# Sharing the weight splitting of the stick-breaking section between Scalar, Vector and GpSimd

A Trainium2 kernel in raw Bass, reviewed for correctness before it was run.

## The reference

~~~python
import math
import jax
import jax.numpy as jnp
from jax import lax
import numpy as np
import jax, jax.numpy as jnp
D_MODEL = 1024
BATCH = 1
SEQ = 1024
DEPTH = 1
MIX_WIDTH = D_MODEL
PLE_DIM = 256
DA_WIDTH = MIX_WIDTH // 2
DA_HEADS = 4
DA_V_DIM = DA_WIDTH // DA_HEADS
DA_HEAD_DIM = DA_V_DIM // 2
ROT_DIM = DA_HEAD_DIM // 4
ROPE_THETA = 500000.0
Q_BLOCK = 128
HG_WIDTH = MIX_WIDTH - DA_WIDTH
HG_HEADS = 4
HG_KEY_DIM = HG_WIDTH // HG_HEADS
HG_VAL_DIM = HG_WIDTH // HG_HEADS
CHUNK = 64
D_FF = 2816
CONV_WIDTH = 3
EPS = 1e-6
IN_SPLIT_SIZES = (
    DA_HEADS * 2 * DA_HEAD_DIM,
    DA_HEADS * 2 * DA_HEAD_DIM,
    DA_HEADS * DA_V_DIM,
    HG_HEADS * HG_KEY_DIM,
    HG_HEADS * HG_KEY_DIM,
    HG_HEADS * HG_KEY_DIM,
    HG_HEADS * HG_VAL_DIM,
    HG_HEADS * HG_VAL_DIM,
)
IN_COLS = sum(IN_SPLIT_SIZES)
IN_SPLIT_POINTS = tuple(int(c) for c in np.cumsum(IN_SPLIT_SIZES)[:-1])
def rmsnorm(x, g, eps=EPS):
    xf = x.astype(jnp.float32)
    y = xf * lax.rsqrt(jnp.mean(xf * xf, axis=-1, keepdims=True) + eps)
    return (y * g.astype(jnp.float32)).astype(x.dtype)
def partial_rotary(t, positions):
    half = ROT_DIM // 2
    inv_freq = ROPE_THETA ** (-jnp.arange(half, dtype=jnp.float32) / half)
    ang = positions.astype(jnp.float32)[..., None] * inv_freq
    cos = jnp.cos(ang)[:, :, None, None, :]
    sin = jnp.sin(ang)[:, :, None, None, :]
    tr = t[..., :ROT_DIM].astype(jnp.float32)
    x1, x2 = tr[..., :half], tr[..., half:]
    rot = jnp.concatenate([x1 * cos - x2 * sin, x2 * cos + x1 * sin], axis=-1)
    return jnp.concatenate([rot.astype(t.dtype), t[..., ROT_DIM:]], axis=-1)
def diff_attention(q, k, v, lam_q1, lam_k1, lam_q2, lam_k2, subln_g, lambda_init):
    B, S = q.shape[0], q.shape[1]
    f32 = jnp.float32
    lam = (jnp.exp(jnp.sum(lam_q1.astype(f32) * lam_k1.astype(f32)))
           - jnp.exp(jnp.sum(lam_q2.astype(f32) * lam_k2.astype(f32))) + lambda_init)
    scale = DA_HEAD_DIM ** -0.5
    qb = (q * scale).reshape(B, S // Q_BLOCK, Q_BLOCK, DA_HEADS, 2, DA_HEAD_DIM)
    qb = qb.transpose(1, 0, 2, 3, 4, 5)
    def block(qblk):
        s = jnp.einsum('bqhmd,bkhmd->bhmqk', qblk, k, preferred_element_type=f32)
        a = jax.nn.softmax(s, axis=-1)
        w = a[:, :, 0] - lam * a[:, :, 1]
        return jnp.einsum('bhqk,bkhe->bqhe', w.astype(v.dtype), v)
    o = lax.map(block, qb)
    o = o.transpose(1, 0, 2, 3, 4).reshape(B, S, DA_HEADS, DA_V_DIM)
    o = rmsnorm(o, subln_g) * (1.0 - lambda_init)
    return o.reshape(B, S, DA_HEADS * DA_V_DIM)
def _to_chunks(t):
    z, b, s, h, e = t.shape
    return t.reshape(z, b, s // CHUNK, CHUNK, h, e).transpose(2, 0, 1, 4, 3, 5)
def hgrn2_bidirectional(q, zf, zb, v, g, lb_gamma, norm_g, layer):
    B, S = q.shape[0], q.shape[1]
    f32 = jnp.float32
    H, dk, dv = HG_HEADS, HG_KEY_DIM, HG_VAL_DIM
    lb_all = jnp.cumsum(jax.nn.softmax(lb_gamma.astype(f32), axis=1), axis=1)
    lb = lb_all[:, layer].reshape(2, 1, 1, H, dk)
    q4 = q.reshape(B, S, H, dk).astype(f32)
    v4 = v.reshape(B, S, H, dv).astype(f32)
    z = jnp.stack([zf.reshape(B, S, H, dk), zb.reshape(B, S, H, dk)[:, ::-1]], 0).astype(f32)
    log_f = jnp.log(lb + (1.0 - lb) * jax.nn.sigmoid(z))
    k_in = (1.0 - lb) * jax.nn.sigmoid(-z)
    qd = jnp.stack([q4, q4[:, ::-1]], 0)
    vd = jnp.stack([v4, v4[:, ::-1]], 0)
    xs = (_to_chunks(qd), _to_chunks(k_in), _to_chunks(vd), _to_chunks(log_f))
    tri = jnp.tril(jnp.ones((CHUNK, CHUNK), dtype=bool))[:, :, None]
    def step(state, inp):
        qc, kc, vc, gc = inp
        bcum = jnp.cumsum(gc, axis=-2)
        b_last = bcum[..., -1:, :]
        o_inter = jnp.einsum('zbhtk,zbhkv->zbhtv', qc * jnp.exp(bcum), state)
        diff = bcum[..., :, None, :] - bcum[..., None, :, :]
        decay = jnp.exp(jnp.where(tri, diff, -jnp.inf))
        attn = jnp.einsum('zbhtk,zbhtsk->zbhts', qc, decay * kc[..., None, :, :])
        o_intra = jnp.einsum('zbhts,zbhsv->zbhtv', attn, vc)
        k_dec = kc * jnp.exp(b_last - bcum)
        new_state = (jnp.exp(b_last[..., 0, :])[..., None] * state
                     + jnp.einsum('zbhsk,zbhsv->zbhkv', k_dec, vc))
        return new_state, o_inter + o_intra
    state0 = jnp.zeros((2, B, H, dk, dv), f32)
    _, ys = lax.scan(step, state0, xs)
    ys = ys.transpose(1, 2, 0, 4, 3, 5).reshape(2, B, S, H, dv)
    o = ys[0] + ys[1][:, ::-1]
    o = rmsnorm(o, norm_g) * jax.nn.silu(g.reshape(B, S, H, dv).astype(f32))
    return o.reshape(B, S, H * dv).astype(q.dtype)
def conv_glu(h, w_gate, w_up, conv_w, conv_b, w_down):
    S = h.shape[1]
    a = h @ w_gate
    u = h @ w_up
    pad = CONV_WIDTH // 2
    ap = jnp.pad(a, ((0, 0), (pad, pad), (0, 0)))
    c = conv_b
    for j in range(CONV_WIDTH):
        c = c + ap[:, j:j + S] * conv_w[j]
    return (jax.nn.gelu(c, approximate=False) * u) @ w_down
def first_inputs(seed: int = 0) -> dict:
    key = jax.random.key(seed)
    ks = jax.random.split(key, 24)
    f32 = jnp.float32
    def nrm(k, shape, scale):
        return jax.random.normal(k, shape, f32) * scale
    def gain(k, shape):
        return 1.0 + 0.05 * jax.random.normal(k, shape, f32)
    x = nrm(ks[0], (BATCH, SEQ, D_MODEL), 1.0)
    p = nrm(ks[1], (DEPTH, BATCH, SEQ, PLE_DIM), 1.0)
    offsets = jax.random.randint(ks[2], (BATCH, 1), 0, 1024, dtype=jnp.int32)
    positions = offsets + jnp.arange(SEQ, dtype=jnp.int32)[None, :]
    return {
        "x": x,
        "p": p,
        "positions": positions,
        "norm_mix_g": gain(ks[3], (DEPTH, D_MODEL)),
        "w_in": nrm(ks[4], (DEPTH, D_MODEL, IN_COLS), D_MODEL ** -0.5),
        "lam_q1": nrm(ks[5], (DEPTH, DA_HEAD_DIM), 0.1),
        "lam_k1": nrm(ks[6], (DEPTH, DA_HEAD_DIM), 0.1),
        "lam_q2": nrm(ks[7], (DEPTH, DA_HEAD_DIM), 0.1),
        "lam_k2": nrm(ks[8], (DEPTH, DA_HEAD_DIM), 0.1),
        "da_subln_g": gain(ks[9], (DEPTH, DA_V_DIM)),
        "hg_lb_gamma": gain(ks[10], (2, DEPTH + 1, HG_HEADS * HG_KEY_DIM)),
        "hg_norm_g": gain(ks[11], (DEPTH, HG_VAL_DIM)),
        "w_out": nrm(ks[12], (DEPTH, MIX_WIDTH, D_MODEL), MIX_WIDTH ** -0.5),
        "norm_ffn_g": gain(ks[13], (DEPTH, D_MODEL)),
        "w_ffn_gate": nrm(ks[14], (DEPTH, D_MODEL, D_FF), D_MODEL ** -0.5),
        "w_ffn_up": nrm(ks[15], (DEPTH, D_MODEL, D_FF), D_MODEL ** -0.5),
        "ffn_conv_w": nrm(ks[16], (DEPTH, CONV_WIDTH, D_FF), CONV_WIDTH ** -0.5),
        "ffn_conv_b": nrm(ks[17], (DEPTH, D_FF), 0.02),
        "w_ffn_down": nrm(ks[18], (DEPTH, D_FF, D_MODEL), D_FF ** -0.5),
        "norm_ple_g": gain(ks[19], (DEPTH, D_MODEL)),
        "w_ple": nrm(ks[20], (DEPTH, PLE_DIM, D_MODEL), PLE_DIM ** -0.5),
        "w_ple_gate": nrm(ks[21], (DEPTH, D_MODEL, D_MODEL), D_MODEL ** -0.5),
        "final_norm_g": gain(ks[22], (D_MODEL,)),
    }
def first_block(x, p, positions, norm_mix_g, w_in, lam_q1, lam_k1, lam_q2, lam_k2,
              da_subln_g, hg_lb_gamma, hg_norm_g, w_out, norm_ffn_g, w_ffn_gate,
              w_ffn_up, ffn_conv_w, ffn_conv_b, w_ffn_down, norm_ple_g, w_ple,
              w_ple_gate, final_norm_g):
    B, S = x.shape[0], x.shape[1]
    for i in range(DEPTH):
        h = rmsnorm(x, norm_mix_g[i])
        proj = h @ w_in[i]
        da_q, da_k, da_v, hg_q, hg_zf, hg_zb, hg_v, hg_g = jnp.split(proj, IN_SPLIT_POINTS, axis=-1)
        da_q = partial_rotary(da_q.reshape(B, S, DA_HEADS, 2, DA_HEAD_DIM), positions)
        da_k = partial_rotary(da_k.reshape(B, S, DA_HEADS, 2, DA_HEAD_DIM), positions)
        da_v = da_v.reshape(B, S, DA_HEADS, DA_V_DIM)
        lambda_init = 0.8 - 0.6 * math.exp(-0.3 * i)
        o_da = diff_attention(da_q, da_k, da_v, lam_q1[i], lam_k1[i], lam_q2[i], lam_k2[i],
                              da_subln_g[i], lambda_init)
        o_hg = hgrn2_bidirectional(hg_q, hg_zf, hg_zb, hg_v, hg_g, hg_lb_gamma, hg_norm_g[i], i)
        x = x + jnp.concatenate([o_da, o_hg], axis=-1) @ w_out[i]
        x = x + conv_glu(rmsnorm(x, norm_ffn_g[i]), w_ffn_gate[i], w_ffn_up[i],
                         ffn_conv_w[i], ffn_conv_b[i], w_ffn_down[i])
        gate = jax.nn.sigmoid(rmsnorm(x, norm_ple_g[i]) @ w_ple_gate[i])
        x = x + (p[i] @ w_ple[i]) * gate
    return rmsnorm(x, final_norm_g)
HEAD_DIM = 64
CONV_HEADS = 4
ATTN_HEADS = 8
SGU_HEADS = 4
CONV_W = CONV_HEADS * HEAD_DIM
ATTN_W = ATTN_HEADS * HEAD_DIM
SGU_W = SGU_HEADS * HEAD_DIM
D_MIX = CONV_W + ATTN_W + SGU_W
D_IN_PROJ = 3 * CONV_W + 3 * ATTN_W + 2 * SGU_W
CHUNK_2 = 128
D_FF_2 = 4 * D_MODEL
def rms_norm(x, g):
    xf = x.astype(jnp.float32)
    y = xf * lax.rsqrt(jnp.mean(xf * xf, axis=-1, keepdims=True) + EPS)
    return (y * g.astype(jnp.float32)).astype(x.dtype)
def short_conv(x, w):
    s = x.shape[1]
    xp = jnp.pad(x, ((0, 0), (CONV_WIDTH - 1, 0), (0, 0)))
    out = w[0] * xp[:, 0:s]
    for j in range(1, CONV_WIDTH):
        out = out + w[j] * xp[:, j:j + s]
    return out
def stick_breaking_attention(q, k, v):
    s_len = q.shape[1]
    scale = HEAD_DIM ** -0.5
    outs = []
    for qb in range(s_len // Q_BLOCK):
        start = qb * Q_BLOCK
        end = start + Q_BLOCK
        qi = q[:, start:end].astype(jnp.float32)
        kj = k[:, :end].astype(jnp.float32)
        vj = v[:, :end].astype(jnp.float32)
        z = jnp.einsum('bqhd,bkhd->bhqk', qi, kj) * scale
        t_pos = start + jnp.arange(Q_BLOCK)[:, None]
        s_pos = jnp.arange(end)[None, :]
        causal = s_pos < t_pos
        log_beta = jax.nn.log_sigmoid(z)
        log_rem = jnp.where(causal, jax.nn.log_sigmoid(-z), 0.0)
        suffix = lax.cumsum(log_rem, axis=3, reverse=True) - log_rem
        weights = jnp.where(causal, jnp.exp(log_beta + suffix), 0.0)
        o = jnp.einsum('bhqk,bkhd->bqhd', weights, vj)
        outs.append(o.astype(v.dtype))
    return jnp.concatenate(outs, axis=1)
def spatial_gating(u, v, g_v, w_s, b_s):
    bsz, s_len, _ = u.shape
    v = v.reshape(bsz, s_len, SGU_HEADS, HEAD_DIM)
    v = rms_norm(v, g_v.reshape(SGU_HEADS, HEAD_DIM))
    v = v.reshape(bsz, s_len // CHUNK_2, CHUNK_2, SGU_HEADS, HEAD_DIM)
    mask = jnp.tril(jnp.ones((CHUNK_2, CHUNK_2), dtype=w_s.dtype))
    w = w_s * mask
    sv = jnp.einsum('gts,bcsge->bctge', w, v) + b_s.T[:, :, None]
    return u * sv.reshape(bsz, s_len, SGU_W)
def second_inputs(seed: int = 0) -> dict:
    key = jax.random.key(seed)
    ks = jax.random.split(key, 17)
    def nrm(k, shape, scale):
        return jax.random.normal(k, shape, jnp.float32) * scale
    def gain(k, shape):
        return 1.0 + 0.05 * jax.random.normal(k, shape, jnp.float32)
    return {
        "x": nrm(ks[0], (BATCH, SEQ, D_MODEL), 1.0),
        "p": nrm(ks[1], (DEPTH, BATCH, SEQ, PLE_DIM), 1.0),
        "norm1_g": gain(ks[2], (DEPTH, D_MODEL)),
        "w_in": nrm(ks[3], (DEPTH, D_MODEL, D_IN_PROJ), D_MODEL ** -0.5),
        "conv_w": nrm(ks[4], (DEPTH, CONV_WIDTH, CONV_W), CONV_WIDTH ** -0.5),
        "q_norm_g": gain(ks[5], (DEPTH, HEAD_DIM)),
        "k_norm_g": gain(ks[6], (DEPTH, HEAD_DIM)),
        "sgu_norm_g": gain(ks[7], (DEPTH, SGU_W)),
        "sgu_w": nrm(ks[8], (DEPTH, SGU_HEADS, CHUNK_2, CHUNK_2), CHUNK_2 ** -0.5),
        "sgu_b": gain(ks[9], (DEPTH, SGU_HEADS, CHUNK_2)),
        "w_out": nrm(ks[10], (DEPTH, D_MIX, D_MODEL), D_MIX ** -0.5),
        "norm2_g": gain(ks[11], (DEPTH, D_MODEL)),
        "w_ff1": nrm(ks[12], (DEPTH, D_MODEL, D_FF_2), D_MODEL ** -0.5),
        "w_ff2": nrm(ks[13], (DEPTH, D_FF_2, D_MODEL), D_FF_2 ** -0.5),
        "norm3_g": gain(ks[14], (DEPTH, D_MODEL)),
        "w_ple_gate": nrm(ks[15], (DEPTH, D_MODEL, D_MODEL), D_MODEL ** -0.5),
        "w_ple_proj": nrm(ks[16], (DEPTH, PLE_DIM, D_MODEL), PLE_DIM ** -0.5),
    }
def second_block(x, p, norm1_g, w_in, conv_w, q_norm_g, k_norm_g, sgu_norm_g, sgu_w, sgu_b,
              w_out, norm2_g, w_ff1, w_ff2, norm3_g, w_ple_gate, w_ple_proj):
    bsz, s_len, _ = x.shape
    split_idx = list(np.cumsum([CONV_W, CONV_W, CONV_W, ATTN_W, ATTN_W, ATTN_W, SGU_W]))
    h = x
    for i in range(DEPTH):
        hn = rms_norm(h, norm1_g[i])
        proj = hn @ w_in[i]
        a_b, a_c, a_h, q, k, v, c_u, c_v = jnp.split(proj, split_idx, axis=-1)
        y_a = a_b * short_conv(a_c * a_h, conv_w[i])
        q = rms_norm(q.reshape(bsz, s_len, ATTN_HEADS, HEAD_DIM), q_norm_g[i])
        k = rms_norm(k.reshape(bsz, s_len, ATTN_HEADS, HEAD_DIM), k_norm_g[i])
        v = v.reshape(bsz, s_len, ATTN_HEADS, HEAD_DIM)
        y_b = stick_breaking_attention(q, k, v).reshape(bsz, s_len, ATTN_W)
        y_c = spatial_gating(jax.nn.gelu(c_u, approximate=False),
                             jax.nn.gelu(c_v, approximate=False),
                             sgu_norm_g[i], sgu_w[i], sgu_b[i])
        h = h + jnp.concatenate([y_a, y_b, y_c], axis=-1) @ w_out[i]
        f = jnp.square(jax.nn.relu(rms_norm(h, norm2_g[i]) @ w_ff1[i]))
        h = h + f @ w_ff2[i]
        gate = jax.nn.sigmoid(rms_norm(h, norm3_g[i]) @ w_ple_gate[i])
        h = h + gate * (p[i] @ w_ple_proj[i])
    return h
def setup_inputs(seed=0):
    out = dict(first_inputs(seed))
    for name, value in second_inputs(seed + 1).items():
        if name != "x":
            out[name + "_2"] = value
    return out
def reference(
    x, p, positions, norm_mix_g, w_in, lam_q1, lam_k1, lam_q2, lam_k2, da_subln_g, hg_lb_gamma,
    hg_norm_g, w_out, norm_ffn_g, w_ffn_gate, w_ffn_up, ffn_conv_w, ffn_conv_b, w_ffn_down,
    norm_ple_g, w_ple, w_ple_gate, final_norm_g, p_2, norm1_g_2, w_in_2, conv_w_2, q_norm_g_2,
    k_norm_g_2, sgu_norm_g_2, sgu_w_2, sgu_b_2, w_out_2, norm2_g_2, w_ff1_2, w_ff2_2, norm3_g_2,
    w_ple_gate_2, w_ple_proj_2,
):
    x = first_block(
        x, p, positions, norm_mix_g, w_in, lam_q1, lam_k1, lam_q2, lam_k2, da_subln_g,
        hg_lb_gamma, hg_norm_g, w_out, norm_ffn_g, w_ffn_gate, w_ffn_up, ffn_conv_w, ffn_conv_b,
        w_ffn_down, norm_ple_g, w_ple, w_ple_gate, final_norm_g,
    )
    return second_block(
        x, p_2, norm1_g_2, w_in_2, conv_w_2, q_norm_g_2, k_norm_g_2, sgu_norm_g_2, sgu_w_2,
        sgu_b_2, w_out_2, norm2_g_2, w_ff1_2, w_ff2_2, norm3_g_2, w_ple_gate_2, w_ple_proj_2,
    )
_drawn_inputs = setup_inputs
def setup_inputs(seed=0):
    import zlib
    import numpy as np
    out = dict(_drawn_inputs(seed))
    spreads = {}
    factors = {'lam_q1': 64.0,
     'hg_lb_gamma': 3.104,
     'ffn_conv_b': 5.149,
     'norm_ple_g': 6.537,
     'q_norm_g_2': 5.144,
     'k_norm_g_2': 7.132,
     'sgu_norm_g_2': 6.376,
     'sgu_b_2': 4.696,
     'norm3_g_2': 36.358}
    for name, (base, spread) in spreads.items():
        noise = np.random.default_rng([zlib.crc32(name.encode()), seed]).standard_normal(out[name].shape)
        drawn = base * np.exp(spread * noise) if base else spread * noise
        out[name] = jnp.asarray(drawn.astype(out[name].dtype))
    for name, factor in factors.items():
        out[name] = (out[name] * factor).astype(out[name].dtype)
    return out
~~~

## The kernel before

This version passed the check below.

Parts that the change does not touch are left out, as marked.

~~~python
import itertools
from contextlib import ExitStack
import numpy as np
import concourse.bass as bass
from concourse import mybir
F32 = mybir.dt.float32
F32R = mybir.dt.float32r
I32 = mybir.dt.int32
ALU = mybir.AluOpType
ACT = mybir.ActivationFunctionType
AX_X = mybir.AxisListType.X
P = 128
T = 1024
HALF = 512
KT = 8
FT = 22
FT2 = 32
PT = 2
NB = 2
G1 = FT // NB
G2 = FT2 // NB
NE = 2
HEADS = 4
LEVELS = 7
EPS = 1e-6
SBUF_BASE = 16512
LAMBDA_INIT = 0.2
TWO_PI = 2.0 * np.pi
VEC = {}
# ... lines 30 to 37 left out
NVEC = _at
DER = {}
# ... lines 40 to 44 left out
NDER = _at
U_DA = 0
U_HG = U_DA + 3 * HEADS
U_OUT = U_HG + 5 * HEADS
U_OUTH = U_OUT + KT
U_PLE = U_OUTH + KT
U_SB = U_PLE + KT
U_CV = U_SB + 3 * HEADS
U_SV = U_CV + 3
U_CV1 = U_SV + 2
U_SU = U_CV1 + 3
U_OUT2 = U_SU + 2
U_PLE2 = U_OUT2 + KT
U_END = U_PLE2 + KT
N_MIX = 0
N_DA = 1
N_HG = N_DA + HEADS
N_FFN = N_HG + HEADS
N_PLE = N_FFN + 1
N_FIN = N_PLE + 1
N_1 = N_FIN + 1
N_QK = N_1 + 1
N_SG = N_QK + HEADS
N_2 = N_SG + 1
N_3 = N_2 + 1
SPREAD = tuple(range(N_DA, N_HG + HEADS - 1))
SPREAD_QK = tuple(range(N_QK + 1, N_QK + HEADS))
def bc_no(n):
    return n + 1 - len([m for m in SPREAD + SPREAD_QK if m <= n])
F_MIX = 0
# ... lines 75 to 78 left out
B_OF = ("T4", "T1", "T3", "B11", "T2", "B21", "B22")
BANK = (0, 1, 2, 3, 4, 3, 4)
BANK_FIRST = (0, 4, 1, 6, 5, 6, 5)
PRE = 5
COMB = {"T4": 0, "T1": 1, "T3": 2, "T2": 3}
KORD = (0, 4, 1, 5, 2, 6, 3, 7)
KPAIR = KT // 2
SQ_POOL = (0, 6)
T_USED = (3, 6, 8, 10)
# ... lines 88 to 137 left out
DUE = ((E_S3, E_A11), (E_A22, E_S1))
FF1 = Plan(0, G1, 2, 0, 0, 0, 0, (1, 3, 0, 2), (2, 3, 0, 1), 19)
FF2 = Plan(1, G2, 1, FF1.entries, FF1.full, FF1.n_pairs, G1, (0, 2, 1, 3), (0, 1, 2, 3), 13)
MAGIC = 1.5 * 2.0**23
_c2 = np.floor((TWO_PI - 6.28125) * 2.0**20) / 2.0**20
TURN = (6.28125, float(_c2), float(np.float32(TWO_PI - 6.28125 - _c2)))
def half_no(u, hf):
    return 2 * u + hf + 1
SEGS = [seg for j in range(KT) for seg in
        ([(j, HALF * (j // 4), P * (j % 4 + 1), True)] + ([(j, 0, HALF, False)] if j >= 4 else []))]
NSEG = len(SEGS)
# ... lines 149 to 189 left out
S_SUM = 13
def bass_two_blocks(nc, io):
    ctx = ExitStack()
    with ctx:
# ... lines 194 to 196 left out
        def sem(name):
            return ctx.enter_context(nc.semaphore(name))
        KB = 1024
# ... lines 200 to 209 left out
        TMP = 188 * KB
# ... lines 211 to 214 left out
        CST = TMP + 8256 + 8192
# ... lines 216 to 218 left out
        VEC_END = CST + 928 + (4 * NVEC + 31) // 32 * 32
        der = at("der", NDER, VEC_END)
        SM_END = VEC_END + (4 * NDER + 31) // 32 * 32
# ... lines 222 to 342 left out
        ps = ctx.enter_context(nc.psum_tensor("ps", [P, 8, HALF], F32))
        def banks(a, n=2):
            return ps[:, a:a + n, :].rearrange("p a b -> p (a b)")
        x_back = nc.dram_tensor("x_back", (P, KT, T), F32, kind="Internal").ap()
        qk_factors = nc.dram_tensor("qk_factors", (HEADS - 1, 4, 4, T // 4), F32, kind="Internal").ap()
        factors = nc.dram_tensor("factors", (len(SPREAD), KT, P), F32, kind="Internal").ap()
        rope = nc.dram_tensor("rope", (3, 8, T), F32, kind="Internal").ap()
# ... lines 350 to 480 left out
        def _(sp_):
            sp_.dma_start(vec[:, :], io["vec"]).then_inc(vec_in, 16)
            for k in range(KT):
                sp_.dma_start(x[:, k, :], io["x"][:, k, :]).then_inc(x_in[k], 16)
                if k < 2:
                    sp_.dma_start(w_raw[:, k, :], io["w_mix"][k]).then_inc(w_in[k], 16)
                elif k == 2:
                    sp_.dma_start(posi[:, :], io["pos"]).then_inc(pos_in, 16)
# ... lines 489 to 491 left out
            def load_mix(u):
                sp_.wait_ge(w_split, u - 1)
                sp_.dma_start(w_raw[:, u % 2, :], io["w_mix"][u]).then_inc(w_in[u % 2], 16)
            for u in range(2, 4):
                load_mix(u)
# ... lines 497 to 545 left out
            def weights(name, u0, n, cols=(T, T), first=0, skip=0):
                src = io[name]
                def load(i, s, u):
                    sp_.wait_ge(w_split, u - 1)
                    sp_.dma_start(w_raw[:, s, 0:cols[s]],
                                  src[bass.ds(2 * i + s + skip, 1), :, 0:cols[s]].rearrange("u p n -> (u p) n")
                                  ).then_inc(w_in[s], 16)
                with sp_.Fori(first, n // 2, 1) as i:
                    for s in range(2):
                        load(i, s, u0 + 2 * i + s)
            def load_quarter(ff, name, q, i):
                n = ff.pair0 + q
                if q == 0 and i % 2 and ff.turn == 0:
                    sp_.wait_ge(w_split, U_OUT)
                elif q == 0:
                    sp_.wait_ge(w_split, (U_PLE, U_PLE2)[ff.turn] - 1 + i // 2)
                elif i == 0 and ff.begins(q - 1):
                    sp_.wait_ge(e_lo, ff.down_entry((q - 1) // ff.pairs - 1, 3) + 1)
# ... lines 564 to 580 left out
            for k in range(2 * KT):
                u = U_OUT + k
                sp_.wait_ge(w_split, u - 1)
                sp_.dma_start(w_raw[:, u % 2, 0:HALF], io["w_out"][k]).then_inc(w_in[u % 2], 16)
                if k == 0:
                    spread_factors(N_HG + HEADS - 2)
                if k == 1:
                    sp_.wait_ge(acc_full, half_no(U_OUT - 1, 1))
                    for j in range(KT):
                        sp_.dma_start(xpart[j][:, :], io["x"][:, KORD[j], :]).then_inc(x_in[j], 16)
# ... lines 591 to 621 left out
            def feed_forward_weights(ff, first, second, p_name, emb_name, u0):
# ... lines 623 to 646 left out
                for u in range(u0, u0 + 2):
                    sp_.wait_ge(e_lo, (ff.emb_entry(1, 1) if u > u0 else ff.down_entry(ff.groups - 1, 3)) + 1)
                    sp_.dma_start(w_raw[:, u % 2, :], io[emb_name][NE + u - u0]).then_inc(w_in[u % 2], 16)
            feed_forward_weights(FF1, "w_gu", "w_dn", "p", "w_ple", U_PLE)
            weights("w_ple", U_PLE, KT, first=1, skip=NE)
            def spread_qk_factors(p):
# ... lines 653 to 656 left out
                for t in range(2):
                    for hh in range(2):
                        src = qk_factors[p - 1, :, 2 * t + hh, :].rearrange("(o r) c -> o r c", o=1)
                        sp_.dma_start(spread_qk[64 * hh:64 * hh + 64, t, :].rearrange("p (r c) -> p r c", r=4),
                                      src.to_broadcast([64, 4, T // 4])).then_inc(qk_fac_in, 16)
            for u in range(U_SB, U_OUT2):
                p, t = divmod(u - U_SB, 3)
                if t == 2 and 2 <= p <= HEADS:
                    spread_qk_factors(p - 1)
                sp_.wait_ge(w_split, u - 1)
                sp_.dma_start(w_raw[:, u % 2, :], io["w_mix2"][u - U_SB]).then_inc(w_in[u % 2], 16)
            weights("w_out2", U_OUT2, KT)
            feed_forward_weights(FF2, "w_f1", "w_f2", "p2", "w_ple2", U_PLE2)
# ... lines 670 to 672 left out
        def _(pool):
            pool.memset(der[:, DER["zero"]:DER["zero"] + 1], 0.0).then_inc(der_ready, 1)
            pool.wait_ge(der_ready, 1)
            zero = der[:, DER["zero"]:DER["zero"] + 1]
            pool.memset(sinm[:, :], 0.0).then_inc(cs_clear, 1)
            pool.memset(cosm[:, :], 1.0).then_inc(cs_clear, 1)
            for m in range(2):
                pool.memset(dqz[m][:, :].bitcast(F32), 0.0).then_inc(z_clear, 1)
            def split(u0, n, cols=(T, T)):
                def one_unit(u, s, turn, high_there, calm=None):
                    if not high_there:
                        if calm:
                            pool.wait_ge(w_ready, calm[0])
                        pool.wait_ge(w_in[s], 16 * (turn + 1))
                        pool.wait_ge(acc_full, half_no(u - 2, 1))
                        nc.gpsimd.tensor_tensor(w_hi[:, s, 0:cols[s]], w_raw[:, s, 0:cols[s]],
                                                zero.to_broadcast([P, cols[s]]), ALU.add).then_inc(w_hi_done, 1)
                    pool.wait_ge(w_hi_done, u + 1)
                    if calm:
                        pool.wait_ge(w_ready, calm[1])
                    nc.gpsimd.tensor_tensor(w_lo[:, s, 0:cols[s]], w_raw[:, s, 0:cols[s]],
                                            w_hi[:, s, 0:cols[s]].bitcast(F32), ALU.subtract).then_inc(w_split, 1)
                if u0 == 0:
                    for s in range(2):
                        one_unit(s, s, 0, True)
                    with pool.Fori(1, n // 2, 1) as i:
                        for s in range(2):
                            one_unit(2 * i + s, s, i, False)
                    for u in range(n, U_HG + 5):
                        one_unit(u, u % 2, u // 2, False, da_calm(u))
                else:
                    with pool.Fori(0, n // 2, 1) as i:
                        for s in range(2):
                            one_unit(u0 + 2 * i + s, s, u0 // 2 + i, False)
            def sums_of_squares(q, k):
                pool.wait_ge(sq_ready, q + k + 1)
                if k:
                    pool.wait_ge(ss_ready, q + k)
                else:
                    pool.wait_ge(ss_zero, {Q_FFN: 1, Q_PLE: 2, Q_2: 3, Q_3: 4}[q])
                nc.gpsimd.tensor_tensor(ss[:, :], ss[:, :], sq[:, k % 2, 0:T], ALU.add).then_inc(ss_ready, 1)
            def lows_and_sums(ff, u0, cols, q):
                for u in range(u0, u0 + KT):
                    s = u % 2
                    pool.wait_ge(w_hi_done, u + 1)
                    nc.gpsimd.tensor_tensor(w_lo[:, s, 0:cols], w_raw[:, s, 0:cols],
                                            w_hi[:, s, 0:cols].bitcast(F32), ALU.subtract).then_inc(w_split, 1)
                    if ff.turn == 0 and u == u0 + 1:
                        low(ff, ff.entry(0, E_A22), quarter[3])
                    if u0 + 2 <= u < u0 + 2 + SQ_POOL[ff.turn]:
                        sums_of_squares(q, u - u0 - 2)
            def low(ff, e, src):
                r = ff.place(e)
                pool.wait_ge(e_hi_done, e + 1)
                nc.gpsimd.tensor_tensor(ring(w_lo, r), src, ring(w_hi, r).bitcast(F32),
                                        ALU.subtract).then_inc(e_lo, 1)
            def feed_forward(ff, q1, u0):
                tt = nc.gpsimd.tensor_tensor
                def unit_low(u):
                    pool.wait_ge(w_hi_done, u + 1)
                    tt(w_lo[:, u % 2, :], w_raw[:, u % 2, :], w_hi[:, u % 2, :].bitcast(F32),
                       ALU.subtract).then_inc(w_split, 1)
                def embedding_low(k):
                    pool.wait_ge(p_hi, 2 * ff.turn + k + 1)
                    tt(e_lo_[k][:, :], p_raw[k][:, :], e_hi[:, k, :].bitcast(F32), ALU.subtract).then_inc(p_lo, 1)
                def chunk_lows(g):
                    for c in range(4):
                        low(ff, ff.down_entry(g, c), quarter[0] if c % 2 else chunk[:, :])
                for q in range(ff.n_pairs):
                    n = ff.pair0 + q
                    for i in (3, 2):
                        pool.wait_ge(quarter_in[i], 16 * (n + 2 * ff.turn + 1))
                    if n:
                        pool.wait_ge(e_lo, (ff.entry(q - 1, E_S4) if q else FF1.entry(FF1.n_pairs - 1, E_S4)) + 1)
                    tt(asum[:, :], quarter[2], quarter[3], ALU.add).then_inc(s_ready, 1)
                    if q or ff.turn:
                        low(ff, ff.entry(q, E_A22), quarter[3])
                    pool.wait_ge(quarter_in[0], 16 * first_loads(ff, q))
                    pool.wait_ge(s_ready, 4 * n + 1)
                    tt(quarter[2], quarter[0], quarter[2], ALU.subtract).then_inc(s_ready, 1)
                    low(ff, ff.entry(q, E_S1), asum[:, :])
                    low(ff, ff.entry(q, E_S3), quarter[2])
                    low(ff, ff.entry(q, E_A11), quarter[0])
                    pool.wait_ge(e_lo, ff.entry(q, E_S1) + 1)
                    tt(asum[:, :], asum[:, :], quarter[0], ALU.subtract).then_inc(s_ready, 1)
                    low(ff, ff.entry(q, E_S2), asum[:, :])
                    if ff.begins(q):
                        chunk_lows(q // ff.pairs - 1)
                    if q:
                        low(ff, ff.entry(q, E_A12), quarter[1])
                    pool.wait_ge(quarter_in[1], 16 * (n + 1))
                    pool.wait_ge(e_lo, ff.entry(q, E_S2) + 1)
                    tt(asum[:, :], quarter[1], asum[:, :], ALU.subtract).then_inc(s_ready, 1)
                    if q == 0:
                        low(ff, ff.entry(q, E_A12), quarter[1])
                    low(ff, ff.entry(q, E_S4), asum[:, :])
                low(ff, ff.emb_entry(0, 0), quarter[2])
                embedding_low(0)
                low(ff, ff.emb_entry(0, 1), quarter[3])
                embedding_low(1)
                chunk_lows(ff.groups - 1)
                for k in range(KT):
                    if k in (0, 2):
                        low(ff, ff.emb_entry(1, k // 2), quarter[2 + k // 2])
                    if k == 6:
                        unit_low(u0)
                    sums_of_squares(q1, k)
                unit_low(u0 + 1)
            split(U_DA, 6)
            pool.wait_ge(w_split, U_OUT)
            split(U_OUT, KT, (HALF, HALF))
            lows_and_sums(FF1, U_OUTH, HALF, Q_FFN)
            feed_forward(FF1, Q_PLE, U_PLE)
            split(U_PLE + 2, U_OUT2 - U_PLE - 2)
            lows_and_sums(FF2, U_OUT2, T, Q_2)
            feed_forward(FF2, Q_3, U_PLE2)
            split(U_PLE2 + 2, KT - 2)
        @block.tensor
        def _(pe):
            mm = nc.tensor.matmul
            def k_step(u, hf, k, s, hi, lo, nk, bank=None, free=None):
                bank = hf if bank is None else bank
                if k == 0 and hf == 0:
                    pe.wait_ge(w_split, u + 1)
                if k == 0 and free is not None:
                    pe.wait_ge(acc_free, free)
                elif k == 0 and bank == hf and not (isinstance(u, int) and half_no(u, hf) <= 2):
                    pe.wait_ge(acc_free, half_no(u, hf) - 2)
                cols = slice(hf * HALF, hf * HALF + HALF)
                wh, wl = w_hi[:, s, k * P:(k + 1) * P], w_lo[:, s, k * P:(k + 1) * P]
                mm(ps[:, bank, :], wh, hi[:, k, cols], start=(k == 0), stop=False)
                mm(ps[:, bank, :], wh, lo[:, k, cols], start=False, stop=False)
                last = mm(ps[:, bank, :], wl, hi[:, k, cols], start=False, stop=(k == nk - 1))
                if k == nk - 1:
                    last.then_inc(acc_full, 1)
                return last
            def gemm_half(u, hf, s, hi, lo, nk, wait_k=None, first=0, end=None):
                for k in range(first, nk if end is None else end):
                    if wait_k:
                        wait_k(k)
                    k_step(u, hf, k, s, hi, lo, nk)
            def fill(slot):
                for u, hf, k in slot:
                    k_step(u, hf, k, u % 2, a_hi, a_lo, KT)
            def fill_out(slot):
                for u, hf, k in slot:
                    if u == U_OUT and hf == 0:
# ... lines 820 to 823 left out
                    if k == 0:
                        if hf == 0:
                            pe.wait_ge(w_split, u + 1)
                        pe.wait_ge(acc_free, half_no(u, hf) - (4 if 0 < j < 7 else 2))
                    out = ps[:, out_bank(j, hf), :]
# ... lines 829 to 833 left out
                    if k == HEADS - 1:
                        last.then_inc(acc_full, 1)
            def gated_half(u, hf, k):
                if k == 0 and hf == 0:
                    pe.wait_ge(w_split, u + 1)
                if k == 0:
                    pe.wait_ge(acc_free, half_no(u, hf) - (4 if u > U_OUTH else 2))
# ... lines 841 to 846 left out
                if k == HEADS - 1:
                    last.then_inc(acc_full, 1)
            def gemm(u, s, hi, lo, nk, wait_k=None):
                gemm_half(u, 0, s, hi, lo, nk, wait_k)
# ... lines 851 to 1235 left out
            for k in range(4, KT):
                k_step(U_SB + 2, 0, k, 0, a_hi, a_lo, KT, 4)
            pe.wait_ge(acc_free, half_no(U_SB, 1))
            row_bcast(N_FIN, 2, hsm[:, 0:P])
            def logits(p, n):
# ... lines 1241 to 1377 left out
        def _(dve):
# ... lines 1379 to 1402 left out
            def prep(q, k, gain, xk, h):
                dve.wait_ge(h_hi, h + k + 1)
                stt(a_lo[:, k, :], xk, gain, a_hi[:, k, :].bitcast(F32), ALU.mult,
                    ALU.subtract).then_inc(h_lo, 1)
                dve.wait_ge(sq_ready, q + k + 1)
                if q + k:
# ... lines 1409 to 1451 left out
            def products():
# ... lines 1453 to 1458 left out
                step(tt(dcol("g0", 0, 8), col("gamma0", 0, 8), dcol("lb", 0, 8), ALU.subtract))
                tt(dcol("g1", 0, 8), col("gamma1", 0, 8), dcol("lb", 0, 8), ALU.subtract).then_inc(g_ready, 1)
            def bounds():
                dve.wait_ge(lam_exp, 1)
# ... lines 1463 to 1475 left out
            for k in range(KT):
                dve.wait_ge(x_in[k], 16)
                dve.wait_ge(h_hi, k + 1)
                stt(a_lo[:, k, :], x[:, k, :], col("norm_mix", k), a_hi[:, k, :].bitcast(F32), ALU.mult,
                    ALU.subtract).then_inc(h_lo, 1)
                if k:
                    first_sum(k - 1)
# ... lines 1483 to 1596 left out
            def mix_low(k, lo, hi):
                dve.wait_ge(f_hi, F_MIX + k + 1)
                tt(lo[:, :], mix[:, k, :], hi[:, :].bitcast(F32), ALU.subtract).then_inc(f_lo, 1)
            def add_part(slot):
                for u, hf in finished(slot, HEADS):
                    k, c = u - U_OUT, slice(hf * HALF, (hf + 1) * HALF)
                    dve.wait_ge(acc_full, half_no(u, hf))
                    dve.wait_ge(x_in[k], 32)
                    tt(xpart[k][:, c], ps[:, out_bank(k, hf), :], xpart[k][:, c], ALU.add).then_inc(acc_free, 1)
            def weights_low(u):
                dve.wait_ge(w_hi_done, u + 1)
                tt(w_lo[:, u % 2, :], w_raw[:, u % 2, :], w_hi[:, u % 2, :].bitcast(F32),
                   ALU.subtract).then_inc(w_split, 1)
            for h in range(HEADS):
                u = U_HG + 5 * h
# ... lines 1612 to 1657 left out
                if h + 1 < HEADS:
                    if h == 0:
                        dve.wait_ge(w_split, U_HG + 5)
                    weights_low(u + 5)
                leave_half(u + 4, 0, hg[:, :])
# ... lines 1663 to 1738 left out
            def rest(k):
                dve.wait_ge(f_hi, F_MIX2 + k + 1)
                tt(b_lo[:, k, :], mix[:, k, :], b_hi[:, k, :].bitcast(F32), ALU.subtract).then_inc(f_lo, 1)
            def add_to_x(u, k, old=None, bank=0):
                for hf in range(2):
                    c = slice(hf * HALF, (hf + 1) * HALF)
                    dve.wait_ge(acc_full, half_no(u, hf))
                    tt(x[:, k, c], ps[:, bank + hf, :], x[:, k, c] if old is None else old[:, c],
                       ALU.add).then_inc(acc_free, 1)
            def staged(of, jj, gain):
# ... lines 1749 to 1755 left out
                step(stt(t3, b[:, HALF:T], g4, t3, ALU.mult, ALU.subtract))
                stt(t4, b[:, 0:HALF], g4, t2, ALU.mult, ALU.subtract).then_inc(t_stage, 1)
            def lows(of, which, jj, gain):
                k = jj
                t0 = 3 * (KPAIR * which + jj)
                dve.wait_ge(t_hi, t0 + 1)
                stt(of.first[jj][1][:, :], x[:, k, 0:HALF], col(gain, k), of.first[jj][0][:, :].bitcast(F32),
                    ALU.mult, ALU.subtract).then_inc(t_lo, 1)
                if jj < 2:
                    lower_low(of, which, jj, gain)
                dve.wait_ge(t_hi, t0 + 3)
                tt(of.comb[jj][1][:, :, :], of.stage[jj][:, :, :], of.comb[jj][0][:, :, :].bitcast(F32),
                   ALU.subtract).then_inc(t_lo, 1)
            def lower_low(of, which, jj, gain):
                k4 = jj + KPAIR
                dve.wait_ge(t_hi, 3 * (KPAIR * which + jj) + 2)
                stt(of.lower[jj][1][:, :], x[:, k4, :], col(gain, k4), of.lower[jj][0][:, :].bitcast(F32),
                    ALU.mult, ALU.subtract).then_inc(t_lo, 1)
            def late_sums(turn, q, first, end):
                for n in range(first, end):
# ... lines 1776 to 1815 left out
            def last_down(ff, h, gain):
                g = ff.groups - 1
                def low(k):
                    dve.wait_ge(h_hi, h + k + 1)
                    stt(a_lo[:, k, :], x[:, k, :], col(gain, k), a_hi[:, k, :].bitcast(F32), ALU.mult,
                        ALU.subtract).then_inc(h_lo, 1)
                dve.wait_ge(hid_lo, NB * (ff.group0 + g) + NB)
                nc.vector.memset(ss[:, :], 0.0).then_inc(ss_zero, 1)
# ... lines 1824 to 1831 left out
            def lower_row(ff, q, first, second, between=(lambda n: None)):
# ... lines 1833 to 1842 left out
                between(1)
                tt(second, second, ps[:, bk[E_S1], :], ALU.subtract).then_inc(f_read, 1)
                tt(uv[:, 1, :], uv[:, 0, :], ps[:, bk[E_S1], :], ALU.subtract).then_inc(f_read, 1)
                between(2)
                dve.wait_ge(f_read, n + 5)
            def hidden_low(of, n, k, src):
                dve.wait_ge(hid_hi, n + 1)
                tt(of.hidden[1][k][:, :], src, of.hidden[0][k][:, :].bitcast(F32), ALU.subtract).then_inc(hid_lo, 1)
            def adds(ff, q):
                due = iter(range(2 * KT if ff.begins(q) else 0))
# ... lines 1853 to 1910 left out
            def final_low(k):
                dve.wait_ge(h_hi, H_1 + k + 1)
                stt(a_lo[:, k, :], x[:, k, :], dcol("fin_n1", k), a_hi[:, k, :].bitcast(F32), ALU.mult,
                    ALU.subtract).then_inc(h_lo, 1)
            def add_squares(k):
                dve.wait_ge(sq_ready, Q_1 + k + 1)
# ... lines 1917 to 1978 left out
                s = NSEG * p + n
                a = sa[:, 2 * (s % 2) + hh, 0:w]
                dve.wait_ge(sa_done, 2 * s + hh + 1)
                if masked:
                    step(tt(a[:, w - P:w], a[:, w - P:w], ctri[:, :], ALU.mult))
                dve.wait_ge(scanned, 2 * s + hh + 1)
                if s >= 2:
                    dve.wait_ge(sw_tr, 2 * (s - 2) + hh + 1)
                top = T if masked else T - SEGS[n - 1][2]
                tt(sw[:, 2 * (s % 2) + hh, 0:w], a, srem[:, hh, top - w + 1:top + 1],
                   ALU.mult).then_inc(sw_ready, 1)
            step(nc.vector.memset(srem[:, :, T:T + 1], 1.0))
            dve.wait_ge(tri_in, 32)
            leave_half(U_SB + 2, 0, sv[:, :], 4)
            head_inverse(N_QK)
            dve.wait_ge(st_bc, bc_no(N_QK))
            for t, gain in enumerate((dcol("qn"), col("kn"))):
                stt(sk[0][:, t, :], sk[0][:, t, :], gain, banks(4 - 2 * t), ALU.mult, ALU.mult).then_inc(qk2_ready, 1)
            leave_half(U_SB + 2, 1, sv[:, :])
            dve.wait_ge(x_out, 16 * KT)
            for p in range(HEADS):
                slots = sb_slots(p)
                u_next = sb_fill(p)[0]
                if p + 1 < HEADS:
                    next_ = [sk[(p + 1) % 2][:, 0, :], sk[(p + 1) % 2][:, 1, :], sv[:, :]]
                else:
                    next_ = [cc[:, j, :] for j in range(3)]
                for n in range(NSEG + 1):
                    if n < NSEG:
                        remains(p, n, 0)
                        remains(p, n, 1)
                        weights(p, n, 0)
                        weights(p, n, 1)
                    if p + 1 < HEADS:
                        if n == S_SUM // 2:
                            head_mean(N_QK + p + 1, 1)
                        elif n == S_SUM // 2 + 1:
                            head_factor(N_QK + p + 1)
                    evict(slots[2 * n] + slots[2 * n + 1], u_next, next_)
                    if p + 1 < HEADS and n == NSEG - 2:
                        dve.wait_ge(qk_fac_in, 64 * (p + 1))
                        for t, gain in enumerate((dcol("qn"), col("kn"))):
                            stt(sk[(p + 1) % 2][:, t, :], sk[(p + 1) % 2][:, t, :], gain, spread_qk[:, t, :],
                                ALU.mult, ALU.mult).then_inc(qk2_ready, 1)
            def short_conv(j):
                dve.wait_ge(acc_free, half_no((U_CV1 if j else U_CV) + 2, 1))
                step(tt(cp[:, 2:T + 2], cc[:, 0, :], cc[:, 1, :], ALU.mult))
                step(ts(cc[:, 0, :], cp[:, 0:T], col("conv2_w0", j), None, ALU.mult))
                step(stt(cc[:, 0, :], cp[:, 1:T + 1], col("conv2_w1", j), cc[:, 0, :], ALU.mult, ALU.add))
                step(stt(cc[:, 0, :], cp[:, 2:T + 2], col("conv2_w2", j), cc[:, 0, :], ALU.mult, ALU.add))
                tt(mix[:, j, :], cc[:, 0, :], cc[:, 2, :], ALU.mult).then_inc(mix_ready, 1)
                dve.wait_ge(mix_ready, 2 * HEADS + j + 1)
            def gate_bias(j):
                dve.wait_ge(gs_mm, j + 1)
                for hh in range(2):
                    r = slice(64 * hh, 64 * hh + 64)
                    tt(chunks(mix[r, 6 + j, :], P), banks(4 + 2 * hh)[r, :].rearrange("p (n t) -> p n t", t=P),
                       gb[r, j, :].rearrange("p (o t) -> p o t", o=1).to_broadcast([64, KT, P]),
                       ALU.add).then_inc(g_done, 1)
            def gate(j):
                dve.wait_ge(g_done, 2 * j + 2)
                dve.wait_ge(gelu_done, j + 3)
                tt(mix[:, 6 + j, :], mix[:, 6 + j, :], gu[:, j, :], ALU.mult).then_inc(mix_ready, 1)
            dve.wait_ge(so_out, 2 * HEADS)
            step(nc.vector.memset(cp[:, 0:2], 0.0))
            leave(U_SV, gv[:, 0, :])
            short_conv(0)
# ... lines 2046 to 2050 left out
            tt(gw[:, :, :], gw[:, :, :], gmask[:, :].rearrange("p (o t) -> p o t", o=1)
               .to_broadcast([P, 4, P]), ALU.mult).then_inc(gw_ready, 1)
            dve.wait_ge(st_bc, bc_no(N_SG))
            for j in range(2):
# ... lines 2055 to 2098 left out
        def _(act):
# ... lines 2100 to 2149 left out
            for k in range(2):
                first_high(k)
                act.wait_ge(w_in[k], 16)
                av(w_hi[:, k, :], w_raw[:, k, :], ACT.Copy).then_inc(w_hi_done, 1)
            first_square(0)
            for k in range(2, KT):
# ... lines 2156 to 2230 left out
            def mix_high(k, hi):
                act.wait_ge(mix_ready, max(k + 1, HEADS))
                av(hi[:, :], mix[:, k, :], ACT.Copy).then_inc(f_hi, 1)
            def weights_high(u):
                act.wait_ge(w_in[u % 2], 16 * (u // 2 + 1))
                act.wait_ge(acc_full, half_no(u - 2, 1))
                av(w_hi[:, u % 2, :], w_raw[:, u % 2, :], ACT.Copy).then_inc(w_hi_done, 1)
            for h in range(HEADS):
                u = U_HG + 5 * h
# ... lines 2240 to 2315 left out
            def output_weights_high(u, cols):
                act.wait_ge(w_split, u)
                act.wait_ge(w_in[u % 2], 16 * (u // 2 + 1))
                act.wait_ge(acc_full, half_no(u - 2, 1))
                av(w_hi[:, u % 2, 0:cols], w_raw[:, u % 2, 0:cols], ACT.Copy).then_inc(w_hi_done, 1)
            def combined_high(of, which, jj):
                act.wait_ge(t_stage, KPAIR * which + jj + 1)
# ... lines 2323 to 2330 left out
            def entry_high(ff, e):
# ... lines 2332 to 2365 left out
                else:
                    act.wait_ge(s_ready, 4 * n + {E_S1: 1, E_S2: 3, E_S4: 4}[i])
                    src = asum[:, :]
                av(ring(w_hi, ff.place(e)), src, ACT.Copy).then_inc(e_hi_done, 1)
            def copy_first(ff, q):
                act.wait_ge(f_full, ff.done(q, E_A11))
# ... lines 2372 to 2414 left out
            def last_down(ff, q, gain, u0):
# ... lines 2416 to 2420 left out
                leave_embedding(ff.turn, KT + 3)
                act.wait_ge(w_in[0], 16 * (u0 // 2 + 1))
                act.wait_ge(f_full, ff.down_done(ff.groups - 1, 2 * KT - 1))
                av(w_hi[:, 0, :], w_raw[:, 0, :], ACT.Copy).then_inc(w_hi_done, 1)
                for n in range(KT + 4, 2 * KT):
                    leave_embedding(ff.turn, n)
                act.wait_ge(w_in[1], 16 * (u0 // 2 + 1))
                act.wait_ge(e_mm, ff.emb_done(1, 1))
                av(w_hi[:, 1, :], w_raw[:, 1, :], ACT.Copy).then_inc(w_hi_done, 1)
            output_weights_high(U_OUTH, HALF)
            mix_high(KT - 1, mg_hi[3])
            output_weights_high(U_OUTH + 1, HALF)
            entry_high(FF1, 0)
            for n in range(KT):
# ... lines 2435 to 2438 left out
                else:
                    act.wait_ge(acc_full, half_no(U_OUTH + n, 1))
                    entry_high(FF1, 3)
                act.wait_ge(acc_free, half_no(U_OUTH + n, 1))
# ... lines 2443 to 2527 left out
                    c = slice(j // 4 * HALF, (j // 4 + 1) * HALF)
                    av(mix[:, 2 + p, c], ps[:, 7, :], ACT.Copy).then_inc(so_out, 1)
            def square(p, t):
                act.wait_ge(acc_free, half_no(U_SB + 3 * p + t, 1))
                act.wait_ge(st_sum, N_QK + p)
                av((c_buf, ss)[t][:, :], sk[p % 2][:, t, :], ACT.Square).then_inc(sq_qk, 1)
            for p in range(HEADS):
                if p == 0:
                    square(0, 0)
                    square(0, 1)
                    act.wait_ge(st_bc, bc_no(N_1))
                    av(rstd_f[:, :], banks(2), ACT.Copy).then_inc(xf_ready, 1)
                    head_sqrt(N_QK)
                    act.wait_ge(x_out, 16 * KT)
                for n in range(NSEG + 2):
                    if n < NSEG:
                        betas(p, n, 0, True)
                        betas(p, n, 1, True)
                    if n == 6 and p + 1 < HEADS:
                        square(p + 1, 1)
                    if n == 0:
                        act.wait_ge(sv_tr, p + 1)
                        av(svt[:, :, :], banks(6).rearrange("p (c e) -> p c e", c=KT),
                           ACT.Copy).then_inc(sv_ready, 1)
                    if 1 <= n <= NSEG:
                        turned_weights(p, n - 1, 0)
                    if n < NSEG:
                        betas(p, n, 0, False)
                        betas(p, n, 1, False)
                    if 1 <= n <= NSEG:
                        turned_weights(p, n - 1, 1)
                    if n >= 2:
                        out_rows(p, n - 2)
                    if p + 1 < HEADS:
                        if n == 4:
                            square(p + 1, 0)
                        elif n == 7:
                            head_sqrt(N_QK + p + 1)
            act.wait_ge(so_out, 2 * HEADS)
            act.dma_start(gw[:, :, :], io["gw"]).then_inc(gate_in, 16)
            act.dma_start(gb[:, :, :], io["gb"]).then_inc(gate_in, 16)
            act.dma_start(gmask[:, :], io["gmask"]).then_inc(gate_in, 16)
            for j in range(2):
                act.wait_ge(acc_free, half_no(U_SV + j, 1))
                av(gv[:, j, :], gv[:, j, :], ACT.Gelu).then_inc(gelu_done, 1)
                act.wait_ge(gelu_done, j + 1)
                act.wait_ge(st_sum, N_SG)
                av((c_buf, ss)[j][:, :], gv[:, j, :], ACT.Square).then_inc(g_sq, 1)
            head_sqrt(N_SG)
            for j in range(2):
                act.wait_ge(g_tr, j + 1)
                av(gvt[:, j, :, :], banks(6 - 4 * j).rearrange("p (c e) -> p c e", c=KT),
                   ACT.Copy).then_inc(gt_ready, 1)
            for j in range(2):
                act.wait_ge(acc_free, half_no(U_SU + j, 1))
                av(gu[:, j, :], gu[:, j, :], ACT.Gelu).then_inc(gelu_done, 1)
                output_weights_high(U_OUT2 + j, T)
                if j == 0:
                    rounded(0, 6, 2 * HEADS + 2)
                    rounded(6, 7, 2 * HEADS + 3)
                else:
                    act.wait_ge(xf_ready, 1)
                    av(rstd[:, :], rstd_f[:, :], ACT.Copy).then_inc(xf_ready, 1)
                    rounded(7, 8, 2 * HEADS + 4)
            load_x(x_back)
            for n in range(KT - 2):
                output_weights_high(U_OUT2 + n + 2, T)
# ... lines 2595 to 2603 left out
            combined_high(of2, 1, 2)
            act.wait_ge(acc_full, half_no(U_OUT2 + KT - 1, 1))
            entry_high(FF2, FF2.entry0 + 2)
            entry_high(FF2, FF2.entry0 + 3)
            act.wait_ge(acc_free, half_no(U_OUT2 + KT - 1, 1))
            highs(of2, 3, "norm2")
            combined_high(of2, 1, 3)
# ... lines 2611 to 2653 left out
def kernel(**inputs):
# ... lines 2655 to 2669 left out
    arrays["pos"] = np.tile(v["positions"].reshape(T // 64, 64), (8, 1))
    vecs = {
# ... lines 2672 to 2675 left out
        "qn": cols(np.tile(v["q_norm_g_2"][0], 2), 1), "kn": cols(np.tile(v["k_norm_g_2"][0], 2), 1),
# ... lines 2677 to 2715 left out
    io = {k: nc.dram_tensor(f"in_{k}", a.shape, mybir.dt.from_np(a.dtype), kind="ExternalInput").ap()
          for k, a in arrays.items()}
    io["out"] = nc.dram_tensor("out_x", (P, KT, T), F32, kind="ExternalOutput").ap()
# ... lines 2719 to 2723 left out
~~~

## The change

In the stick-breaking attention section, GpSimd used to make both float32r halves of every projection weight unit. The change moves eleven of these units, `U_SB + 4` to `U_SB + 14`, to other engines: Scalar makes the high part with `weights_high` and Vector the low part with `weights_low`, at chosen segments of each head's loop. GpSimd keeps the units up to `U_SB + 3`, waits for the other two to finish, and resumes at `U_SV` with `split_ahead` for the odd unit and the ordinary loop after it. The aim is to have weights ready when the tensor engine's filler matmuls want them.

~~~diff
--- before.py
+++ after.py
@@ -703,8 +703,17 @@
                 else:
                     with pool.Fori(0, n // 2, 1) as i:
                         for s in range(2):
                             one_unit(u0 + 2 * i + s, s, u0 // 2 + i, False)
+            def split_ahead(u):
+                s = u % 2
+                pool.wait_ge(w_in[s], 16 * (u // 2 + 1))
+                pool.wait_ge(acc_full, half_no(u - 2, 1))
+                nc.gpsimd.tensor_tensor(w_hi[:, s, :], w_raw[:, s, :], zero.to_broadcast([P, T]),
+                                        ALU.add).then_inc(w_hi_done, 1)
+                pool.wait_ge(w_hi_done, u + 1)
+                nc.gpsimd.tensor_tensor(w_lo[:, s, :], w_raw[:, s, :], w_hi[:, s, :].bitcast(F32),
+                                        ALU.subtract).then_inc(w_split, 1)
             def sums_of_squares(q, k):
                 pool.wait_ge(sq_ready, q + k + 1)
                 if k:
                     pool.wait_ge(ss_ready, q + k)
@@ -782,9 +791,12 @@
             pool.wait_ge(w_split, U_OUT)
             split(U_OUT, KT, (HALF, HALF))
             lows_and_sums(FF1, U_OUTH, HALF, Q_FFN)
             feed_forward(FF1, Q_PLE, U_PLE)
-            split(U_PLE + 2, U_OUT2 - U_PLE - 2)
+            split(U_PLE + 2, U_SB - U_PLE + 2)
+            pool.wait_ge(w_split, U_SV)
+            split_ahead(U_SV)
+            split(U_SV + 1, U_OUT2 - U_SV - 1)
             lows_and_sums(FF2, U_OUT2, T, Q_2)
             feed_forward(FF2, Q_3, U_PLE2)
             split(U_PLE2 + 2, KT - 2)
         @block.tensor
@@ -2008,8 +2020,16 @@
                         remains(p, n, 0)
                         remains(p, n, 1)
                         weights(p, n, 0)
                         weights(p, n, 1)
+                    if n == 1:
+                        if p == 0:
+                            dve.wait_ge(w_split, U_SB + 4)
+                        weights_low(U_SB + 3 * p + 4)
+                    elif n == (4 if p + 1 < HEADS else 6):
+                        weights_low(U_SB + 3 * p + 5)
+                    elif n == 9 and p + 1 < HEADS:
+                        weights_low(U_SB + 3 * p + 6)
                     if p + 1 < HEADS:
                         if n == S_SUM // 2:
                             head_mean(N_QK + p + 1, 1)
                         elif n == S_SUM // 2 + 1:
@@ -2557,8 +2577,14 @@
                     if 1 <= n <= NSEG:
                         turned_weights(p, n - 1, 1)
                     if n >= 2:
                         out_rows(p, n - 2)
+                    if n == 0:
+                        weights_high(U_SB + 3 * p + 4)
+                    elif n == (3 if p + 1 < HEADS else 5):
+                        weights_high(U_SB + 3 * p + 5)
+                    elif n == 8 and p + 1 < HEADS:
+                        weights_high(U_SB + 3 * p + 6)
                     if p + 1 < HEADS:
                         if n == 4:
                             square(p + 1, 0)
                         elif n == 7:
~~~

## The check

The check is the build for the chip, then a run in the instruction-level simulator with its race detector on. The run must end, and the outputs must be finite and agree with the reference within bounds. The ways it can end:

A. it passes
B. a data race: two accesses to the same memory (SBUF, PSUM or DRAM) that nothing orders, a PSUM bank conflict among them
C. a semaphore race: a wait that different increments can meet, or an increment or clear that is not ordered with a wait and can change what the wait sees
D. deadlock or hang: instructions wait on each other for ever, whether the build finds the cycle, the simulator stops, or the run times out
E. NaN or inf turns up in an output or on the way
F. wrong values: finite, but they differ from the reference by more than the check allows
G. a read of memory that was never written or still holds another tile's data, or an access out of bounds
H. the build refuses the kernel: no space, an operand or instruction that the hardware rules do not allow, or a check of the builder such as low-precision accumulation
I. the chip stops the program with an error

## The review, before the run

Numbers used below: `U_SB`=56, `U_CV`=68, `U_SV`=71, `U_OUT2`=78, `NSEG`=12.

**Coverage of units.**
- `split(U_PLE + 2, U_SB - U_PLE + 2)` is `split(50, 10)`, five trips, units 50..59.
- The p loop gives 60,61,62 / 63,64,65 / 66,67,68 / 69,70 on both Scalar and Vector.
- `split_ahead(71)` uses slot 1 and waits for `w_in[1]` at 16*36. `split(72, 6)` starts at an even unit, with turns 36..38, and covers 72..77.
- No unit is missed or done twice.

**`w_split`.**
- Vector waits for `U_SB + 4` = 60 before its first moved increment, so the sixty for units 0 to 59 come first.
- Vector's last increment makes 71, which is what `pool.wait_ge(w_split, U_SV)` waits for. Both handovers of this counter are ordered.

**`w_hi_done`, return to GpSimd.** `w_split` at 71 implies that all of Scalar's high parts are done. Safe.

**`w_hi_done`, handover to Scalar at unit 60.** This place deserves the least trust.
- `weights_high(60)` waits for `w_in[0]` at 16*31 and for `acc_full` at `half_no(58, 1)` = 118.
- The load of unit 60 needs only `w_split` at 59, and 118 means only that unit 58 has been multiplied. Neither orders GpSimd's high part of unit 59.
- If Scalar's increment could come first, GpSimd's `pool.wait_ge(w_hi_done, u + 1)` for 59 could be met by it.
- `output_weights_high` has `act.wait_ge(w_split, u)` for the same kind of handover; `weights_high` has no such line.
- An edge can still exist through the tensor engine. Scalar passes `act.wait_ge(sv_tr, p + 1)` first. If filler of unit 59 precedes those transposes, its `pe.wait_ge(w_split, u + 1)` at 60 gives the order. That part of the tensor program is not shown.
- The shown part of the earlier handover at `U_HG + 5` has the same form, with a wait on Vector and none inside `weights_high`.

**Slots of `w_hi` and `w_lo`.**
- Scalar overwrites unit u-2's high part only after `acc_full` reaches `half_no(u - 2, 1)`.
- Vector writes the low part after `w_hi_done`, so it inherits that order. The tensor engine reads after `w_split`. Safe.

**`w_raw`.** Reload of u waits for `w_split` at u-1, meaning the low part of u-2 is done, and Scalar's read precedes that. Safe.

**Deadlock, Scalar against the fill.**
- At n=3 Scalar waits for unit `U_SB + 3p + 3` to be multiplied. The existing `square(p + 1, 0)` at n=4 already waited for its eviction, one segment later.
- By then Scalar has done `betas` of segment 3 and turned the weights of segment 2, so the tensor engine should be able to reach that slot.
- At n=8 Scalar needs unit `U_SB + 3p + 4`, which `square(p + 1, 1)` already needed at n=6.
- For p=3, unit 70 waits for unit 68 at n=5.
- Vector's matching low parts come at n=1, 4 (6 for p=3) and 9, each one segment after Scalar's. There is no cycle in the visible code.

**Deadlock, Sync queue.**
- `spread_qk_factors(1)` precedes the load of 64. Sync reaches it after loading 63, which needs unit 61's low part at p=0, n=4. Vector wants the factors at n=10.
- Unit 64 is wanted only at p=1, n=3. The same spacing holds for 67, and 70 is wanted later still, at p=3, n=5.

**Late consumers.** GpSimd is idle until Vector reaches n=6 of head 3, then prepares 71, whose load needs `w_split` at 70. The fill of head 3 has only three destinations, `cc[:, 0..2, :]`, for units 68..70, so it should not need 71.

**Numerics and rules.** High parts become a Scalar Copy into the same `w_hi` and low parts a Vector subtract, as in the HGRN section. All operands span full partitions in SBUF. No allocation changes, and no new read of unwritten data appears.

The counts, slots and waits close. Only the first Scalar increment of `w_hi_done` rests on order that the visible lines do not prove. The earlier handover of the same form passed, so a pass is somewhat more likely than a reported semaphore race.

A 0.50, B 0.05, C 0.33, D 0.07, E 0.005, F 0.02, G 0.01, H 0.01, I 0.005

Forecast: A.

## The result

The version failed with a semaphore race.

~~~text
SemaphoreRace: Activation (I-24685) increments semaphore 104:w_hi_done from 60 to 61 and is not ordered after Pool (I-2137)'s wait for it >= 60, which can be met by Pool (I-2133) (incremented it to 60) and also by this update: on hardware the wait may pass after either.
~~~

## The repair

A later version passed the same check. Against the failing version:

~~~diff
--- before.py
+++ after.py
@@ -2573,18 +2573,20 @@
                         turned_weights(p, n - 1, 0)
                     if n < NSEG:
                         betas(p, n, 0, False)
                         betas(p, n, 1, False)
                     if 1 <= n <= NSEG:
                         turned_weights(p, n - 1, 1)
                     if n >= 2:
                         out_rows(p, n - 2)
                     if n == 0:
+                        if p == 0:
+                            act.wait_ge(w_split, U_SB + 4)
                         weights_high(U_SB + 3 * p + 4)
                     elif n == (3 if p + 1 < HEADS else 5):
                         weights_high(U_SB + 3 * p + 5)
                     elif n == 8 and p + 1 < HEADS:
                         weights_high(U_SB + 3 * p + 6)
                     if p + 1 < HEADS:
                         if n == 4:
                             square(p + 1, 0)
                         elif n == 7:
~~~

## Why

The fault is an unordered handover of the counter `w_hi_done` from GpSimd to Scalar.

Each unit adds one to this counter, so unit u takes it from u to u+1. `U_SB` is 56. The shortened loop `split(U_PLE + 2, U_SB - U_PLE + 2)` is `split(50, 10)`. Its last trip, i=4 with s=1, handles unit 50+8+1 = 59.

For unit 59 GpSimd issues the add that writes `w_hi[:, 1, :]` and raises `w_hi_done` to 60. It then runs `pool.wait_ge(w_hi_done, u + 1)`, a wait for 60, and last the subtract that reads the same `w_hi` slot. The wait exists to show that its own add has finished.

Unit 60 now belongs to Scalar, through `weights_high(U_SB + 3 * p + 4)` at p=0, n=0. Its guards are these:
- `act.wait_ge(w_in[u % 2], 16 * (u // 2 + 1))`: the load of unit 60 is complete. Sync issues that load after `w_split` reaches u-1 = 59, which shows only that GpSimd finished unit 58.
- `act.wait_ge(acc_full, half_no(u - 2, 1))`: 118, which shows that unit 58 has been multiplied.

Neither guard mentions unit 59. Scalar may therefore add its one while GpSimd is still making the high part of 59. The counter would go from 59 to 60 by Scalar's hand, and GpSimd's wait for 60 would pass early. In the simulated run GpSimd came first, so the message shows Scalar moving it "from 60 to 61". The checker objects that nothing forces that order: the wait "can be met by Pool (I-2133) (incremented it to 60) and also by this update".

The change did guard the neighbouring counter. Vector runs `dve.wait_ge(w_split, U_SB + 4)` before its first moved `weights_low`. That orders Vector's moved increments of `w_split` after GpSimd's for unit 59. Scalar does not pass through that line.

An edge through the tensor engine might have saved it, had Scalar already waited for something that follows the multiplication of unit 59. The report shows that no such edge ordered this increment.

The repair places `act.wait_ge(w_split, U_SB + 4)`, under `if p == 0:`, before the first moved `weights_high`. `w_split` reaches 60 only with GpSimd's subtract for unit 59, which comes after the contested wait in GpSimd's program. Scalar's increment is thus ordered after that wait.

This is a cure, not a silencing: the second way of meeting the wait no longer exists. Once is enough, because Scalar alone raises `w_hi_done` for units 60 to 70. At the return, GpSimd's wait for `w_split` at `U_SV` implies that all of these are done.

Both lines of the repair belong to the cure. With nothing else changed the version passed, so the unit counts, the slots, Vector's placements and `split_ahead` were not at fault under this check. How often Scalar would win in practice is not settled.

## On a chip

The tool says that on hardware the wait may pass after either increment; GpSimd could then start the subtract for unit 59 on the strength of Scalar's unit 60, and a stale `w_hi` there would give a wrong low part and silently wrong numbers. The Trainium skill (GPSIMD Engine Reference) describes stale reads where a different core wrote the partitions, whereas here the add and the subtract cover the same partitions and columns. Whether the wrong value would really appear is therefore not settled by anything shown.

## The review in hindsight

The review found the exact place, the right units and the right numbers (unit 60, `w_split` at 59, 118), and wrote that GpSimd's wait for 59 "could be met by it". It still forecast A, with 0.33 on C.

The step that went wrong is its close: "The earlier handover of the same form passed, so a pass is somewhat more likely". It saw no wait inside the body of `weights_high` and took the earlier handover to be unguarded on Scalar. A guard can equally stand at the call site, which is where this repair puts it, so the body alone proved nothing. The other support, a possible edge through the tensor engine, rested on an order in the tensor program that is not printed.

The shown code already leaned the other way. `output_weights_high` carries `act.wait_ge(w_split, u)` for the same kind of takeover. The change itself guards Vector's first moved increment of `w_split` with `dve.wait_ge(w_split, U_SB + 4)` and gives Scalar's first moved increment of `w_hi_done` no such guard. With two counters changing hands and one guard, the unguarded one deserved the larger chance.

## What to carry to other kernels

When work moves from one engine to another, list every semaphore whose incrementer changes, and for each find the line that orders the new engine's first increment after the old engine's last increment of it, and look at every wait, on any engine, that an early increment could meet. A guard on one engine does not by itself cover a different counter raised by another engine. A wait by which an engine confirms its own previous instruction counts too: any other engine's increment that may come early can meet it.
